# A change to a kernel

A Trainium2 kernel in Tile for eight cores. Each change is traced through the code before it is run; then its result is given, and at the end why.

## The inputs

From the reference program:

~~~python
D_MODEL = 1024
BATCH = 1
SEQ = 1024
DEPTH = 1
DEC_BATCH = 1
DEC_SEQ = 256
PAST_LEN = 128
GRID_W = 64
N_HEADS = 8
HEAD_DIM = 64
ATTN_WIDTH = N_HEADS * HEAD_DIM
CONV_WIDTH = D_MODEL - ATTN_WIDTH
WIN_H_MAX = 8
WIN_W = 16
Q_COL_BLOCK = 16
K_COL_BLOCK = Q_COL_BLOCK + WIN_W
D_FF = 2816
PROJ_WIDTH = 3 * ATTN_WIDTH + 3 * CONV_WIDTH + 2 * D_MODEL
DEEPNORM_ALPHA = (2 * DEPTH) ** 0.25
DEEPNORM_BETA = (8 * DEPTH) ** -0.25
LN_EPS = 1e-5
kernel_name = 'hybrid_natten_shortconv_deepnorm_encoder'
_first_inputs = setup_float32
_narrow_inputs = setup_float32
~~~

The reference program's inputs, by name, type and shape, before any split over the cores:

~~~text
x_prompt: bfloat16 [1, 1024, 1024]
x_sample: bfloat16 [1, 256, 1024]
w_in: bfloat16 [1, 1024, 5120]
b_in: bfloat16 [1, 5120]
attn_rpb: bfloat16 [1, 8, 15, 31]
sc_conv_w: bfloat16 [1, 3, 512]
sc_conv_b: bfloat16 [1, 512]
w_br_attn: bfloat16 [1, 512, 1024]
w_br_conv: bfloat16 [1, 512, 1024]
w_o: bfloat16 [1, 1024, 1024]
b_o: bfloat16 [1, 1024]
ln1_g: bfloat16 [1, 1024]
ln1_b: bfloat16 [1, 1024]
ffn_w_up: bfloat16 [1, 1024, 5632]
ffn_b_up: bfloat16 [1, 5632]
ffn_conv_w: bfloat16 [1, 3, 5632]
ffn_conv_b: bfloat16 [1, 5632]
ffn_w_down: bfloat16 [1, 2816, 1024]
ffn_b_down: bfloat16 [1, 1024]
ln2_g: bfloat16 [1, 1024]
ln2_b: bfloat16 [1, 1024]
~~~

## The kernel

This version passes the check below.

~~~python
import numpy as np
import concourse.bass as bass
from concourse import mybir
from concourse.masks import make_identity
BF = mybir.dt.bfloat16
F32 = mybir.dt.float32
OP = mybir.AluOpType
ACT = mybir.ActivationFunctionType
ALPHA = 2.0 ** 0.25
EPS = 1e-5
AXES = ("core_a", "core_b", "hbm")
NEG = -1e30
EARLY = 1
def input_shard_spec():
    return {
        "x_prompt": (None, AXES, None),
        "x_sample": (None, AXES, None),
        "attn_rpb": (None, AXES, None, None),
        "sc_conv_w": (None, None, AXES),
        "sc_conv_b": (None, AXES),
    }
def kernel(tc, ins, outs):
    nc = tc.nc
    pid = nc.partition_id()
    D = 1024
    KD = 8
    FF = 2816
    HT = 164
    xp = ins["x_prompt"][0]
    xs = ins["x_sample"][0]
    w_in = ins["w_in"][0]
    b_in = ins["b_in"][0]
    w_up = ins["ffn_w_up"][0]
    w_dn = ins["ffn_w_down"][0]
    qj = np.arange(64)
    js = np.clip(qj - 8, 0, 48)
    valid = (qj[None, :] >= js[:, None]) & (qj[None, :] < js[:, None] + 16)
    mask_np = np.where(valid, 0.0, NEG).astype(np.float32)
    mask_c = nc.inline_tensor(np.concatenate([mask_np, mask_np], 0), "attn_mask")
    pp = np.arange(128)
    tok_c = nc.inline_tensor(np.concatenate(
        [np.where(pp[:, None] % t == pp[None, :] % t, t / 128.0, 0.0) for t in (64, 32)], 1).astype(np.float32),
        "token_mean")
    edge_np = np.ones((8, 4), np.float32)
    edge_np[0, 0] = edge_np[0, 2] = 0.0
    edge_np[7, 1] = edge_np[7, 3] = 0.0
    edge_c = nc.inline_tensor(edge_np, "edge_mask")
    rpb_pad = nc.dram_tensor("rpb_pad", [64, 640], BF)
    from contextlib import ExitStack
    with ExitStack() as es:
        es.enter_context(tc.manual_schedule())
        P1 = es.enter_context(tc.sbuf_pool(name="p1", bufs=1))
        PE = es.enter_context(tc.sbuf_pool(name="pe", bufs=1))
        PW = es.enter_context(tc.sbuf_pool(name="pw", bufs=11))
        PR = es.enter_context(tc.sbuf_pool(name="pr", bufs=2))
        PH = es.enter_context(tc.sbuf_pool(name="ph", bufs=3))
        PS = es.enter_context(tc.psum_pool(name="ps", bufs=5))
        PT = es.enter_context(tc.psum_pool(name="pt", bufs=3))
        cursor = {"early": 0, "mid": 0, "late": 0}
        def shared(when, shape, dt, name):
            size = int(np.prod(shape[1:])) * (4 if dt == F32 else 2)
            off = cursor[when]
            cursor[when] = off + (size + 127) // 128 * 128
            return PE.tile(shape, dt, name=name, offset=off)
        def mm_bank():
            return PS.tile([128, 512], F32, name="mmb")
        def tr_bank(shape, dt):
            return PT.tile(shape, dt, name="trb")
        ident = P1.tile([128, 128], BF, name="ident")
        make_identity(nc, ident[:])
        ones = P1.tile([128, 128], BF, name="ones")
        nc.vector.memset(ones[:], 1.0 / D)
        half = P1.tile([128, 1], F32, name="half")
        nc.vector.memset(half[:], -0.5)
        ones_f = P1.tile([128, 1], F32, name="ones_f")
        nc.vector.memset(ones_f[:], 1.0)
        q = nc.gpsimd
        def wslot(shape):
            return PW.tile(shape, BF, name="wslot")
        xpn = shared("early", [128, D], BF, "xpn")
        xsn = shared("early", [32, D], BF, "xsn")
        rp = shared("early", [1, 640], BF, "rp")
        nc.vector.memset(rp[:], 0.0)
        nc.scalar.dma_start(out=rp[:, 64:529], in_=ins["attn_rpb"][0, 0].rearrange("d c -> (d c)").unsqueeze(0))
        maskt = shared("early", [128, 64], F32, "maskt")
        nc.scalar.dma_start(out=maskt[:], in_=mask_c[:, :])
        nc.sync.dma_start(out=xpn[:], in_=xp)
        nc.sync.dma_start(out=xsn[:], in_=xs)
        rows = [shared("early", [128, 128], BF, f"rows{i}") for i in range(4)]
        for r in rows[::-1]:
            nc.vector.memset(r[:], 0.0)
        rA = shared("early", [128, 10, KD, 64], BF, "rA")
        rB = shared("early", [128, 10, KD, 64], BF, "rB")
        rS = shared("early", [128, 10, KD, 32], BF, "rS")
        nc.vector.memset(rA[:, 9], 0.0)
        nc.vector.memset(rB[:, 0], 0.0)
        nc.vector.memset(rS[:, 0:10:9], 0.0)
        wq = shared("early", [128, KD, 3, 2, 64], BF, "wq")
        w_in_k = w_in.rearrange("(k p) c -> p k c", p=128)
        for i in range(3):
            for h in range(2):
                nc.sync.dma_start(out=wq[:, :, i, h, :],
                                  in_=w_in_k[:, :, bass.ds(pid * 64 + (3 * h + i) * 512, 64)])
        Ts = shared("early", [128, 16, 64], BF, "Ts")
        Tn = shared("early", [128, 8, 64], BF, "Tn")
        for h in range(2):
            q.dma_start(out=rows[3][0:6, 64 * h:64 * h + 64],
                        in_=b_in[0:3072].rearrange("(g c) -> g c", g=6)[:, bass.ds(pid * 64, 64)])
        q.dma_start(out=rows[3][6:9, 64:128], in_=ins["sc_conv_w"][0])
        q.dma_start(out=rows[3][9:10, 64:128], in_=ins["sc_conv_b"][:, :])
        nc.scalar.dma_start(out=rpb_pad[:, :], in_=rp[:].unsqueeze(1).to_broadcast([1, 64, 640]))
        skew = bass.AP(rpb_pad, 79, [[639, 64], [31, 15], [1, 64]])
        nc.scalar.dma_start(out=Ts[0:64, 0:15, :], in_=skew)
        nc.scalar.dma_start(out=Ts[64:128, 1:16, :], in_=skew)
        dummy = P1.tile([128, 4], F32, name="dummy")
        nc.scalar.activation(dummy[:, 0:1], half[:], ACT.Exp)
        junk = P1.tile([128, 512], BF, name="junk")
        nc.vector.memset(junk[:], 0.0)
        def warm(n):
            pb = mm_bank()
            for _ in range(n):
                nc.tensor.matmul(pb[:], lhsT=junk[:, 0:128], rhs=junk[:], start=True, stop=True)
        sxA = P1.tile([128, KD, 64], BF, name="sxA")
        sxB = P1.tile([128, KD, 64], BF, name="sxB")
        sxS = P1.tile([128, KD, 32], BF, name="sxS")
        xo = P1.tile([128, KD, HT], BF, name="xo")
        pieces = [(rA[:, 1:9], sxA), (rB[:, 1:9], sxB), (rS[:, 1:9], sxS)]
        with tc.collective(replica_groups=[list(range(8))], shared_outs=[p_[0] for p_ in pieces], sems=3) as cc:
            warm(3)
            tb = tr_bank([128, KD, 128], BF)
            for k in range(KD):
                nc.tensor.transpose(tb[:, k, :], xpn[:, k * 128:(k + 1) * 128], ident[:])
            nc.vector.tensor_copy(sxA[:], tb[:, :, 0:64])
            nc.vector.tensor_copy(sxB[:], tb[:, :, 64:128])
            tbs = tr_bank([128, KD, 32], BF)
            for k in range(KD):
                nc.tensor.transpose(tbs[:, k, :], xsn[:, k * 128:(k + 1) * 128], ident[0:32, 0:32])
            nc.vector.tensor_copy(sxS[:], tbs[:])
            incs = [cc.remote_dma_broadcast_einops(d, s_[:], remote_sem=sem, repeat="R p k t -> S p R k t")
                    for (d, s_), sem in zip(pieces, cc.sems)]
            for (d, s_), sem, inc in zip(pieces, cc.sems, incs):
                cc.wait_inc(sem, inc, acquire=[d])
        nc.vector.tensor_copy(xo[:, :, 1:65], sxA[:])
        nc.vector.tensor_copy(xo[:, :, 65:129], sxB[:])
        nc.vector.tensor_copy(xo[:, :, 131:163], sxS[:])
        cw = ins["ffn_conv_w"][0]
        def rowload(tile, r0, n, src):
            q.dma_start(out=tile[r0:r0 + n, :], in_=src.rearrange("(n c) -> n c", c=128))
        rowload(rows[0], 88, 16, b_in[3072:5120])
        rowload(rows[0], 104, 8, ins["b_o"][0])
        rowload(rows[0], 112, 8, ins["ln1_g"][0])
        rowload(rows[0], 120, 8, ins["ln1_b"][0])
        rowload(rows[0], 0, 44, ins["ffn_b_up"][0])
        rowload(rows[0], 44, 44, cw[0])
        rowload(rows[1], 0, 44, cw[1])
        rowload(rows[1], 44, 44, cw[2])
        rowload(rows[2], 0, 44, ins["ffn_conv_b"][0])
        rowload(rows[2], 44, 8, ins["ffn_b_down"][0])
        def after_arrival(dma):
            tc.add_manual_dep(dma.ins, arrived.ins.name, mybir.DependencyInfo(
                mybir.DependencyClass.Sync, mybir.DependencyReason.DATA), reason="the all-gather goes first")
        pv = nc.vector.partition_id()
        arrived = nc.vector.tensor_copy(
            xo[:, :, 129:130], rA[:, bass.ds(pv + 2, 1), :, 0:1].rearrange("p r k t -> p (r k) t"))
        edge = P1.tile([128, 4], F32, name="edge")
        smalls = [(edge[:], edge_c[bass.ds(pid, 1), :].to_broadcast([128, 4]))]
        tok = P1.tile([128, 256], F32, name="tok")
        smalls.append((tok[:], tok_c[:, :]))
        g2 = [P1.tile([128, n], BF, name=f"g2{n}") for n in (512, 256)]
        b2 = [P1.tile([128, n], BF, name=f"b2{n}") for n in (512, 256)]
        for ts, src in ((g2, ins["ln2_g"][:, :]), (b2, ins["ln2_b"][:, :])):
            for t, n in zip(ts, (512, 256)):
                tk = n // 8
                for j in range(D // n):
                    smalls.append((t[tk * j:tk * j + tk, :], src[:, n * j:n * j + n].to_broadcast([tk, n])))
        def small():
            if smalls:
                o_, i_ = smalls.pop(0)
                nc.sync.dma_start(out=o_, in_=i_)
        wg = []
        for s in range(4):
            w = wslot([128, KD, 512])
            dma = nc.sync.dma_start(out=w[:], in_=w_in_k[:, :, 3072 + s * 512:3072 + (s + 1) * 512])
            if s == 0:
                after_arrival(dma)
            wg.append(w)
        wbr = []
        wba = ins["w_br_attn"][0].rearrange("(r p) c -> p r c", p=64)
        wbc = ins["w_br_conv"][0].rearrange("(r p) c -> p r c", p=64)
        for s in range(2):
            w = wslot([128, 8, 512])
            nc.sync.dma_start(out=w[0:64], in_=wba[:, :, s * 512:(s + 1) * 512])
            nc.sync.dma_start(out=w[64:128], in_=wbc[:, :, s * 512:(s + 1) * 512])
            small()
            wbr.append(w)
        wo = []
        w_o_k = ins["w_o"][0].rearrange("(k p) c -> p k c", p=128)
        for s in range(2):
            w = wslot([128, KD, 512])
            nc.sync.dma_start(out=w[:], in_=w_o_k[:, :, s * 512:(s + 1) * 512])
            small()
            wo.append(w)
        wu = []
        w_up_k = w_up.rearrange("(k p) c -> p k c", p=128)
        wd = []
        w_dn_k = w_dn.rearrange("(k p) c -> p k c", p=128)
        def load_up(ss, after=None):
            for s in ss:
                w = wslot([128, KD, 512])
                for h in range(2):
                    dma = nc.sync.dma_start(out=w[:, :, 256 * h:256 * h + 256],
                                            in_=w_up_k[:, :, FF * h + s * 256:FF * h + (s + 1) * 256])
                    if after is not None:
                        tc.add_manual_dep(dma.ins, after.ins.name, mybir.DependencyInfo(
                            mybir.DependencyClass.Sync, mybir.DependencyReason.DATA), reason="the all-to-all goes first")
                        after = None
                small()
                wu.append(w)
        def load_down():
            for s in range(6):
                n = 4 if s < 5 else 2
                w = wslot([128, 4, D])
                nc.sync.dma_start(out=w[:, 0:n, :], in_=w_dn_k[:, 4 * s:4 * s + n, :])
                wd.append(w)
        load_up(range(EARLY))
        warm(18)
        cols = P1.tile([128, 512], F32, name="cols")
        def columns(i):
            tb = tr_bank([128, 128], BF)
            nc.tensor.transpose(tb[:], rows[i][:], ident[:])
            nc.vector.tensor_copy(cols[:, i * 128:(i + 1) * 128], tb[:])
        c_bup, c_w0, c_bg, c_bo, c_g1, c_b1 = 0, 44, 88, 104, 112, 120
        c_w1, c_w2, c_qkv, c_sc = 128, 172, 384, 390
        c_cb, c_bd = 256, 300
        def col(c):
            return cols[:, c:c + 1]
        qb = P1.tile([128, 4], F32, name="qb")
        nc.vector.memset(qb[0:64, 3:4], 0.125)
        nc.vector.memset(qb[64:128, 3:4], 1.0)
        NT = 1280
        qkv = [shared("early", [128, NT], BF, f"qkv{i}") for i in range(3)]
        z = shared("early", [128, 1284], BF, "z")
        za = shared("mid", [128, 1284], BF, "za")
        for c0 in (0, 1025, 1026, 1283):
            nc.gpsimd.memset(z[64:128, c0:c0 + 1], 0.0)
        def part(ap, c):
            if c == 2:
                return ap[:, 1024:1280].rearrange("p (r t) -> p r t", t=32)
            return ap[:, 0:1024].rearrange("p (r h t) -> p r h t", h=2, t=64)[:, :, c, :]
        for c in range(3):
            src = (rA, rB, rS)[c]
            n = 512 if c < 2 else 256
            for i in range(3):
                pb = mm_bank()
                for k in range(KD):
                    nc.tensor.matmul(pb[:, 0:n], lhsT=wq[:, k, i].rearrange("p h c -> p (h c)"),
                                     rhs=src[:, 1:9, k, :], start=k == 0, stop=k == KD - 1)
                if c == 0 and i == 0:
                    columns(3)
                    nc.vector.tensor_scalar(qb[0:64, 0:1], cols[0:64, c_qkv:c_qkv + 1], 0.125, None, OP.mult)
                    nc.vector.tensor_copy(qb[0:64, 1:3], cols[0:64, c_qkv + 1:c_qkv + 3])
                    nc.vector.tensor_copy(qb[64:128, 0:3], cols[64:128, c_qkv + 3:c_qkv + 6])
                dst = part(qkv[i], c)
                sp = pb[:, 0:n].rearrange("p (r t) -> p r t", r=8)
                if i == 0:
                    nc.scalar.activation(dst, sp, ACT.Identity, bias=qb[:, 0:1], scale=qb[:, 3:4])
                elif i == 1:
                    nc.vector.tensor_scalar(dst, sp, qb[:, 1:2], None, OP.add)
                else:
                    nc.scalar.activation(dst, sp, ACT.Identity, bias=qb[:, 2:3])
            if c == 0:
                for h, n0 in ((0, 0), (1, 1)):
                    hp = slice(64 * h, 64 * h + 64)
                    mk = maskt[hp].unsqueeze(1)
                    nc.vector.tensor_tensor(Ts[hp, n0:n0 + 15], Ts[hp, n0:n0 + 15], mk.to_broadcast([64, 15, 64]), OP.add)
                    nc.vector.memset(Ts[hp, 15 * (1 - h)], 0.0)
                    nc.vector.tensor_copy(Tn[hp], Ts[hp, 3 + n0:11 + n0])
            if c == 1:
                nc.vector.tensor_copy(xo[:, :, 0:1], rB[:, bass.ds(pv, 1), :, 63:64].rearrange("p r k t -> p (r k) t"))
            if c == 2:
                nc.vector.tensor_copy(xo[:, :, 130:131], rS[:, bass.ds(pv, 1), :, 31:32].rearrange("p r k t -> p (r k) t"))
                nc.vector.tensor_copy(xo[:, :, 163:164], rS[:, bass.ds(pv + 2, 1), :, 0:1].rearrange("p r k t -> p (r k) t"))
            if c == 1:
                nc.vector.tensor_tensor(z[64:128, 1:1025], qkv[0][64:128, 0:1024], qkv[2][64:128, 0:1024], OP.mult)
        nc.vector.tensor_tensor(z[64:128, 1027:1283], qkv[0][64:128, 1024:1280], qkv[2][64:128, 1024:1280], OP.mult)
        qT, kT, vT = (t[0:64] for t in qkv)
        gbT = qkv[1][64:128]
        send = P1.tile([128, 8, HT], BF, name="send")
        recv = P1.tile([128, 8, HT], BF, name="recv")
        a2a = ExitStack()
        cc = a2a.enter_context(tc.collective(replica_groups=[list(range(8))], shared_outs=[recv[:]], sems=1))
        nc.gpsimd.memset(send[:, 0, 0:1], 0.0)
        nc.gpsimd.memset(send[:, 7, 129:130], 0.0)
        nc.gpsimd.memset(send[:, 0, 130:131], 0.0)
        nc.gpsimd.memset(send[:, 7, 163:164], 0.0)
        cs = lambda i: cols[64:128, c_sc + i:c_sc + i + 1]
        zb, ze = z[64:128], za[64:128, 1:1283]
        gp_ = nc.gpsimd
        gp_.tensor_scalar(ze, zb[:, 1:1283], cs(1), cs(3), OP.mult, OP.add)
        zt = shared("early", [128, 1284], BF, "zt")[64:128, 1:1283]
        for tap in (0, 2):
            gp_.tensor_scalar(zt, zb[:, tap:tap + 1282], cs(tap), None, OP.mult)
            gp_.tensor_tensor(ze, ze, zt, OP.add)
        gp_.tensor_tensor(send[64:128, :, 1:129], za[64:128, 1:1025].rearrange("p (s t) -> p s t", t=128),
                          gbT[:, 0:1024].rearrange("p (s t) -> p s t", t=128), OP.mult)
        gp_.tensor_tensor(send[64:128, :, 131:163], za[64:128, 1027:1283].rearrange("p (s t) -> p s t", t=32),
                          gbT[:, 1024:1280].rearrange("p (s t) -> p s t", t=32), OP.mult)
        def halos(eng, p0):
            s = send[p0:p0 + 64]
            eng.tensor_copy(s[:, 0:7, 129:130], s[:, 1:8, 1:2])
            eng.tensor_copy(s[:, 1:8, 0:1], s[:, 0:7, 128:129])
            eng.tensor_copy(s[:, 0:7, 163:164], s[:, 1:8, 131:132])
            eng.tensor_copy(s[:, 1:8, 130:131], s[:, 0:7, 162:163])
        halos(gp_, 64)
        st = P1.tile([128, 40], F32, name="st")
        gh = P1.tile([128, 16], F32, name="gh")
        tg = P1.tile([128, 16, HT], F32, name="tg")
        gates = iter(range(16))
        def gate():
            m = next(gates, None)
            if m is None:
                return
            pb = mm_bank()
            w = wg[m // 4]
            for k in range(KD):
                nc.tensor.matmul(pb[:, 0:HT], lhsT=w[:, k, (m % 4) * 128:(m % 4) * 128 + 128],
                                 rhs=xo[:, k, :], start=k == 0, stop=k == KD - 1)
            nc.scalar.activation(tg[:, m, :], pb[:, 0:HT], ACT.Tanh, bias=gh[:, m:m + 1], scale=0.5)
        Vn = shared("early", [128, 17, 64], BF, "Vn")
        groups = [(0, [128 * j for j in range(8)]), (8, [128 * j + 64 for j in range(7)]),
                  (15, [1024, 1152])]
        def v_group(base, offs):
            tb = tr_bank([128, 8, 64], BF)
            for j, o in enumerate(offs):
                nc.tensor.transpose(tb[:, j, :], vT[:, o:o + 128], ident[0:64, 0:64])
            nc.vector.tensor_copy(Vn[:, base:base + len(offs), :], tb[:, 0:len(offs), :])
        xa = P1.tile([128, KD, HT], F32, name="xa")
        blocks = [(r, r + 1, True) for r in range(0, 16, 2)] + [(r, r + 1, False) for r in range(0, 4, 2)]
        state = {}
        def scores(n):
            i0, i1, prompt = blocks[n]
            nk = 512 if prompt else 256
            win = [min(max(i - 4, 0), 8) if prompt else 0 for i in (i0, i1)]
            tb0 = 0 if prompt else 1024
            bases = [w - i + 7 for w, i in zip(win, (i0, i1))]
            if bases[0] == bases[1]:
                assert bases[0] == 3
                table = Tn[:, 0:nk // 64, :]
            else:
                table = Ts[:, bases[0]:bases[0] + nk // 64, :]
            sb = mm_bank()
            for h, i in enumerate((i0, i1)):
                k0 = tb0 + 64 * win[h]
                nc.tensor.matmul(sb[64 * h:64 * h + 64, 0:nk], lhsT=qT[:, tb0 + 64 * i:tb0 + 64 * i + 64],
                                 rhs=kT[:, k0:k0 + nk], start=True, stop=True)
            s1 = PR.tile([128, 512], F32, name="s1")
            nm = st[:, 4 * n:4 * n + 1]
            nc.vector.tensor_tensor_reduce(s1[:, 0:nk], sb[:, 0:nk], table.rearrange("p a b -> p (a b)"),
                                           -1.0, 3e38, OP.add, OP.min, nm)
            pr = PR.tile([128, 512], BF, name="pr")
            sm = st[:, 4 * n + 1:4 * n + 2]
            nc.scalar.activation(pr[:, 0:nk], s1[:, 0:nk], ACT.Exp, bias=nm, scale=-1.0, accum_out=sm)
            state[n] = (win, nk, pr, sm)
        def normed(n):
            win, nk, pr, sm = state[n]
            rs = st[:, 4 * n + 2:4 * n + 3]
            nc.vector.reciprocal(rs, sm)
            pn = PR.tile([128, 512], BF, name="pn")
            nc.vector.tensor_scalar(pn[:, 0:nk], pr[:, 0:nk], rs, None, OP.mult)
            state[n] = (win, nk, pn)
        def turned(n):
            win, nk, pn = state[n]
            tb = tr_bank([128, 4, 128], BF)
            nch = nk // 128
            for c in range(nch):
                nc.tensor.transpose(tb[:, c, :], pn[:, c * 128:(c + 1) * 128], ident[:])
            pT = PR.tile([128, 4, 128], BF, name="pT")
            nc.vector.tensor_copy(pT[:, 0:nch, :], tb[:, 0:nch, :])
            state[n] = (win, nch, pT)
        def values(n):
            win, nch, pT = state.pop(n)
            i0, i1, prompt = blocks[n]
            yb = tr_bank([64, 128], F32)
            for h in range(2):
                for c in range(nch):
                    if not prompt:
                        vi = 15 + c
                    elif win[h] % 2 == 0:
                        vi = win[h] // 2 + c
                    else:
                        vi = 8 + (win[h] - 1) // 2 + c
                    nc.tensor.matmul(yb[:, 64 * h:64 * h + 64], lhsT=Vn[:, vi, :],
                                     rhs=pT[:, c, 64 * h:64 * h + 64], start=c == 0, stop=c == nch - 1)
            if prompt:
                nc.scalar.copy(send[0:64, i0 // 2, 1:129], yb[:])
            else:
                s0 = 4 * (i0 // 2)
                nc.scalar.copy(send[0:64, s0:s0 + 4, 131:163], yb[:].rearrange("p (s t) -> p s t", t=32))
        nb = len(blocks)
        for i in range(nb + 3):
            if i < nb:
                scores(i)
            if 1 <= i <= nb:
                normed(i - 1)
            if i < 3:
                v_group(*groups[i])
            if i in (1, 7, 8):
                columns((1, 7, 8).index(i))
            if i == 1:
                nc.vector.tensor_scalar(gh[:], cols[:, c_bg:c_bg + 16], 0.5, None, OP.mult)
            if i >= 1:
                gate()
            if i == 4:
                for k in range(KD):
                    nc.gpsimd.tensor_scalar(xa[:, k, :], xo[:, k, :], ALPHA, col(c_bo + k), OP.mult, OP.add)
            if 2 <= i < nb + 2:
                turned(i - 2)
            if i >= 3:
                values(i - 3)
        halos(nc.vector, 0)
        (rsem,) = cc.sems
        inc = cc.remote_dma_broadcast_einops(recv[:], send[:], remote_sem=rsem, rearrange="R p S t -> S p R t")
        cc.wait_inc(rsem, inc, acquire=[recv[:]])
        a2a.close()
        for _ in range(16):
            gate()
        mT = shared("late", [128, KD, HT], BF, "mT")
        for m in range(8):
            pa = mm_bank()
            pc = mm_bank()
            w = wbr[m // 4]
            ms = slice((m % 4) * 128, (m % 4) * 128 + 128)
            for r in range(8):
                mm = nc.tensor.matmul(pa[:, 0:HT], lhsT=w[0:64, r, ms], rhs=recv[0:64, r, :], start=r == 0, stop=r == 7)
                nc.tensor.matmul(pc[:, 0:HT], lhsT=w[64:128, r, ms], rhs=recv[64:128, r, :], start=r == 0, stop=r == 7)
                if m == 0 and r == 0:
                    load_up(range(EARLY, 11), mm)
                    load_down()
            m1 = PR.tile([128, HT], F32, name="m1")
            m2 = PR.tile([128, HT], F32, name="m2")
            nc.vector.scalar_tensor_tensor(m1[:], tg[:, m, :], 1.0, pa[:, 0:HT], OP.add, OP.mult)
            nc.vector.scalar_tensor_tensor(m2[:], tg[:, 8 + m, :], 1.0, pc[:, 0:HT], OP.add, OP.mult)
            nc.gpsimd.tensor_tensor(mT[:, m, :], m1[:], m2[:], OP.add)
        bup = cols[:, c_bup:c_bup + 44]
        w0 = cols[:, c_w0:c_w0 + 44]
        w2 = cols[:, c_w2:c_w2 + 44]
        vmin = shared("late", [128, HT], F32, "vmin")
        b1m = shared("late", [128, HT], BF, "b1m")
        cbias = shared("late", [128, 3, 44], F32, "cbias")
        ed = shared("late", [128, 44, 4], F32, "ed")
        ag = P1.tile([128, 16], F32, name="ag")
        em = P1.tile([128, 4], F32, name="em")
        def conv_constants():
            gp_.tensor_scalar(em[:], edge[:], -1.0, 1.0, OP.mult, OP.add)
            gp_.memset(vmin[:], EPS)
            gp_.memset(b1m[:], 1.0)
            for c0, st_, e0 in ((0, 163, 0), (129, 1, 1)):
                e1 = slice(e0, 4 if e0 == 0 else 3, 3 if e0 == 0 else 1)
                cc_ = slice(c0, c0 + st_ + 1, st_)
                gp_.tensor_scalar(vmin[:, cc_], em[:, e1], 1e36, EPS, OP.mult, OP.add)
                gp_.tensor_copy(b1m[:, cc_], edge[:, e1])
            gp_.tensor_scalar(b1m[:], b1m[:], col(c_b1), None, OP.mult)
            gp_.tensor_tensor(cbias[:, 0, :], bup, w0, OP.mult)
            gp_.tensor_tensor(cbias[:, 1, :], bup, w2, OP.mult)
            gp_.tensor_tensor(cbias[:, 2, :], bup, cols[:, c_w1:c_w1 + 44], OP.mult)
            gp_.tensor_tensor(cbias[:, 2, :], cbias[:, 2, :], cols[:, c_cb:c_cb + 44], OP.add)
            for i in range(2):
                gp_.tensor_tensor(cbias[:, 2, :], cbias[:, 2, :], cbias[:, i, :], OP.add)
            for i, side in ((0, 0), (1, 1), (2, 0), (3, 1)):
                gp_.tensor_scalar(ed[:, :, i], cbias[:, side, :], em[:, i:i + 1], None, OP.mult)
            gp_.tensor_scalar(ag[:, 0:8], cols[:, c_g1:c_g1 + 8], ALPHA, None, OP.mult)
            gp_.tensor_scalar(ag[:, 8:16], cols[:, c_b1:c_b1 + 8], ALPHA, None, OP.mult)
            gp_.tensor_tensor(ag[:, 8:16], ag[:, 8:16], cols[:, c_bd:c_bd + 8], OP.add)
        conv_constants()
        y = shared("late", [128, KD, HT], BF, "y")
        ysq = shared("late", [128, KD, HT], BF, "ysq")
        pm = tr_bank([128, 512], F32)
        pq = tr_bank([128, 512], F32)
        nc.scalar.activation(dummy[:, 1:2], tg[:, 15, 0:1], ACT.Square)
        nc.scalar.activation(dummy[:, 2:3], dummy[:, 1:2], ACT.Sqrt)
        def mixed(pb, m):
            nc.vector.scalar_tensor_tensor(y[:, m, :], pb[:, 0:HT], 0.5, xa[:, m, :], OP.mult, OP.add)
            nc.scalar.activation(ysq[:, m, :], y[:, m, :], ACT.Square)
        def stats(k):
            nc.tensor.matmul(pm[:, 0:HT], lhsT=ones[:], rhs=y[:, k, :], start=k == 0, stop=k == KD - 1)
            nc.tensor.matmul(pq[:, 0:HT], lhsT=ones[:], rhs=ysq[:, k, :], start=k == 0, stop=k == KD - 1)
        pbs = [mm_bank() for _ in range(4)]
        for k in range(KD):
            for m in range(4):
                nc.tensor.matmul(pbs[m][:, 0:HT], lhsT=wo[0][:, k, m * 128:m * 128 + 128],
                                 rhs=mT[:, k, :], start=k == 0, stop=k == KD - 1)
        for m in range(4):
            mixed(pbs[m], m)
        for m in range(4, 8):
            pb = mm_bank()
            for k in range(KD):
                nc.tensor.matmul(pb[:, 0:HT], lhsT=wo[1][:, k, (m % 4) * 128:(m % 4) * 128 + 128],
                                 rhs=mT[:, k, :], start=k == 0, stop=k == KD - 1)
            mixed(pb, m)
            if m >= 5:
                for k in range(2 * (m - 5), 2 * (m - 4)):
                    stats(k)
        stats(6)
        stats(7)
        msq = shared("late", [128, HT], F32, "msq")
        var = shared("late", [128, HT], F32, "var")
        rstd = shared("late", [128, HT], BF, "rstd")
        nmr = shared("late", [128, HT], BF, "nmr")
        nc.scalar.activation(msq[:], pm[:, 0:HT], ACT.Square)
        nc.vector.scalar_tensor_tensor(var[:], pq[:, 0:HT], EPS, msq[:], OP.add, OP.subtract)
        warm(12)
        nc.vector.tensor_tensor(var[:], var[:], vmin[:], OP.max)
        nc.vector.reciprocal(var[:], var[:])
        nc.scalar.activation(rstd[:], var[:], ACT.Sqrt)
        nc.vector.tensor_tensor(nmr[:], pm[:, 0:HT], rstd[:], OP.mult)
        x1 = shared("late", [128, KD, HT], BF, "x1")
        xa1 = shared("late", [128, KD, HT], BF, "xa1")
        for k in range(KD):
            nc.vector.tensor_tensor(y[:, k, :], y[:, k, :], rstd[:], OP.mult)
            nc.vector.tensor_tensor(y[:, k, :], y[:, k, :], nmr[:], OP.subtract)
            if k == 0:
                nc.vector.scalar_tensor_tensor(x1[:, k, :], y[:, k, :], col(c_g1 + k), b1m[:], OP.mult, OP.add)
                continue
            if k in (3, 6):
                nc.vector.tensor_scalar(x1[:, k, :], y[:, k, :], col(c_g1 + k), col(c_b1 + k), OP.mult, OP.add)
            else:
                nc.scalar.activation(x1[:, k, :], y[:, k, :], ACT.Identity, bias=col(c_b1 + k), scale=col(c_g1 + k))
            gp_.tensor_tensor(x1[:, k, 129:131], x1[:, k, 129:131], edge[:, 1:3], OP.mult)
            gp_.tensor_tensor(x1[:, k, 0:164:163], x1[:, k, 0:164:163], edge[:, 0:4:3], OP.mult)
        nc.scalar.activation(dummy[:, 3:4], var[:, 0:1], ACT.Gelu_apprx_tanh)
        hT = shared("late", [128, 22, 162], BF, "hT")
        live = {}
        def up(m, banks, outer=None):
            w, mi = wu[m // 2], m % 2
            for gv in range(2):
                for k in range(KD) if outer is None else [outer]:
                    nc.tensor.matmul(banks[gv], lhsT=w[:, k, gv * 256 + mi * 128:gv * 256 + mi * 128 + 128],
                                     rhs=x1[:, k, :], start=k == 0, stop=k == KD - 1)
        def taps(m, banks):
            u1 = PH.tile([128, 2, 162], BF, name="u1")
            for gv in range(2):
                c = m + 22 * gv
                nc.scalar.activation(u1[:, gv, :], banks[gv][:, 1:163], ACT.Identity,
                                     bias=cbias[:, 2, c:c + 1], scale=col(c_w1 + c))
            e = ed[:, m:m + 23:22, :]
            for c0, st_, e0 in ((0, 130, 0), (127, 34, 1)):
                sl = u1[:, :, c0:c0 + st_ + 1:st_]
                gp_.tensor_tensor(sl, sl, e[:, :, e0:4:2], OP.subtract)
            live[m] = (banks, u1)
        def other_taps(m):
            banks, u1 = live[m]
            ac = PR.tile([128, 2, 162], BF, name="ac")
            h = PH.tile([128, 2, 162], BF, name="hh")
            for gv in range(2):
                c = m + 22 * gv
                nc.vector.scalar_tensor_tensor(ac[:, gv, :], banks[gv][:, 0:162], col(c_w0 + c), u1[:, gv, :],
                                               OP.mult, OP.add)
                nc.vector.scalar_tensor_tensor(h[:, gv, :], banks[gv][:, 2:164], col(c_w2 + c), ac[:, gv, :],
                                               OP.mult, OP.add)
            live[m] = h
        def glu(m):
            h = live.pop(m)
            gl = PR.tile([128, 162], BF, name="gl")
            nc.scalar.activation(gl[:], h[:, 0, :], ACT.Gelu_apprx_tanh)
            gp_.tensor_tensor(hT[:, m, :], gl[:], h[:, 1, :], OP.mult)
        first = [[mm_bank()[:, 0:HT] for _ in range(2)] for _ in range(2)]
        for k in range(KD):
            for m in range(2):
                up(m, first[m], k)
        for m in range(22 + 2):
            if m < 22:
                if m < 2:
                    banks = first[m]
                else:
                    b = mm_bank()
                    banks = [b[:, 0:HT], b[:, 256:256 + HT]]
                    up(m, banks)
                taps(m, banks)
            if 1 <= m < 23:
                other_taps(m - 1)
            if m >= 2:
                glu(m - 2)
            if 4 <= m < 4 + KD:
                for k in (m - 4,):
                    gp_.tensor_scalar(xa1[:, k, :], y[:, k, :], ag[:, k:k + 1], ag[:, 8 + k:9 + k], OP.mult, OP.add)
        o0 = outs[0][0].rearrange("(r b t) c -> t r b c", b=2, t=64)
        o1 = outs[1][0].rearrange("(r t) c -> t r c", t=32)
        groups = [(0, 64, 512, 0), (64, 64, 512, 0), (130, 32, 256, 1)]
        accs = []
        for t0, tk, n, v in groups:
            acc = tr_bank([128, n], F32)
            per = n // 128
            for k in range(KD):
                j = k // per
                nc.tensor.matmul(acc[tk * j:tk * j + tk, (k % per) * 128:(k % per) * 128 + 128],
                                 lhsT=xa1[:, k, t0 + 1:t0 + 1 + tk], rhs=ident[:],
                                 start=k % per == 0, stop=False, tile_position=(0, tk * j))
            accs.append(acc)
        outp = [wslot([128, 8, n]) for _, _, n, _ in groups]
        mvs = []
        def down(gi, ks):
            t0, tk, n, v = groups[gi]
            for k in ks:
                for j in range(D // n):
                    nc.tensor.matmul(accs[gi][tk * j:tk * j + tk, :], lhsT=hT[:, k, t0:t0 + tk],
                                     rhs=wd[k // 4][:, k % 4, j * n:(j + 1) * n],
                                     start=False, stop=k == 21, tile_position=(0, tk * j))
        epsm = P1.tile([128, 2], F32, name="epsm")
        gp_.memset(epsm[:, 0:1], 0.0)
        gp_.memset(epsm[:, 1:2], EPS)
        def moments(gi):
            bs = PH.tile([128, 6], F32, name="bs")
            mv = PH.tile([128, 2], F32, name="mv")
            nc.vector.bn_stats(bs[:], accs[gi][:])
            nc.vector.bn_aggr(mv[:], bs[:])
            nc.vector.scalar_tensor_tensor(mv[:, 1:2], mv[:, 0:1], mv[:, 0:1], mv[:, 1:2], OP.mult, OP.add)
            mvs.append(mv)
        def pooled(gi):
            t0, tk, n, v = groups[gi]
            sq = PH.tile([128, 8], F32, name="sq")
            pst = mm_bank()
            w = tok[:, 128 * v:128 * v + 128]
            nc.tensor.matmul(pst[:, 0:2], lhsT=w, rhs=epsm[:], start=True, stop=False)
            nc.tensor.matmul(pst[:, 0:2], lhsT=w, rhs=mvs[gi][:], start=False, stop=True)
            nc.vector.tensor_copy(sq[:, 0:2], pst[:, 0:2])
            nc.vector.scalar_tensor_tensor(sq[:, 2:3], sq[:, 0:1], sq[:, 0:1], sq[:, 1:2], OP.mult, OP.subtract)
            nc.vector.tensor_scalar(sq[:, 3:4], sq[:, 2:3], -1.0, EPS, OP.mult, OP.max)
            gp_.tensor_tensor(sq[:, 4:5], sq[:, 3:4], half[:], OP.pow)
            return sq
        def finish(gi, sq):
            t0, tk, n, v = groups[gi]
            t1 = shared("late", [128, n], F32, f"ln{gi}")
            nc.vector.scalar_tensor_tensor(t1[:], accs[gi][:], sq[:, 0:1], g2[v][:], OP.subtract, OP.mult)
            o = shared("late", [128, n], BF, f"o{gi}")
            nc.vector.scalar_tensor_tensor(o[:], t1[:], sq[:, 4:5], b2[v][:], OP.mult, OP.add)
            return cc.remote_dma_broadcast_einops(outp[gi][:], o[:], remote_sem=cc.sems[gi], repeat="R p c -> S p R c")
        with tc.collective(replica_groups=[list(range(8))], shared_outs=[g_[:] for g_ in outp], sems=3) as cc:
            incs = []
            down(0, range(22))
            moments(0)
            down(1, range(6))
            incs.append(finish(0, pooled(0)))
            down(1, range(6, 22))
            moments(1)
            down(2, range(10))
            sq = pooled(1)
            down(2, range(10, 22))
            incs.append(finish(1, sq))
            moments(2)
            incs.append(finish(2, pooled(2)))
            for g_, sem, inc in zip(outp, cc.sems, incs):
                cc.wait_inc(sem, inc, acquire=[g_[:]])
        for gi, (t0, tk, n, v) in enumerate(groups):
            for j in range(D // n):
                cs_ = slice(j * n, j * n + n)
                dst = o1[:, :, cs_] if v else o0[:, :, gi, cs_]
                (nc.sync if j % 2 else nc.scalar).dma_start(out=dst, in_=outp[gi][tk * j:tk * j + tk])
~~~

## The check

Each version is built for the chip and then run in the instruction-level simulator with its race detector on. The run must end, and the outputs must be finite and agree with the reference within bounds. A version can fail by a data race, a semaphore race, a deadlock, NaN or inf, wrong values, a read of memory that it has not written, or a refusal by the build. The simulator fills memory that was never written with NaN and refuses most reads of bytes that still belong to an earlier tile. Tile gives a tile its slot at its first write; tiles of one tag take their slots in the order in which the code first writes them, while other ready work may be reordered; a deadlock over slots is found when the kernel is built.

## Change 1, to the kernel above

~~~diff
--- before.py
+++ after.py
@@ -1,6 +1,7 @@
 import numpy as np
 import concourse.bass as bass
 from concourse import mybir
+from concourse.libnrt import PhysicalAddress, get_dma_mask_from_physical, logical_to_physical_core_id
 from concourse.masks import make_identity
 BF = mybir.dt.bfloat16
 F32 = mybir.dt.float32
@@ -19,6 +20,10 @@
         "sc_conv_w": (None, None, AXES),
         "sc_conv_b": (None, AXES),
     }
+def to_rank0(arm):
+    rank = arm.logical % 8
+    phys = [logical_to_physical_core_id(arm.logical - rank + r, arm.node_id_4 & 1, trn_type="TRN2") for r in range(8)]
+    return rank, PhysicalAddress.from_phys(phys[0]), [get_dma_mask_from_physical(p, phys[0]) for p in phys]
 def kernel(tc, ins, outs):
     nc = tc.nc
     pid = nc.partition_id()
@@ -633,23 +638,25 @@
             nc.vector.scalar_tensor_tensor(t1[:], accs[gi][:], sq[:, 0:1], g2[v][:], OP.subtract, OP.mult)
             o = shared("late", [128, n], BF, f"o{gi}")
             nc.vector.scalar_tensor_tensor(o[:], t1[:], sq[:, 4:5], b2[v][:], OP.mult, OP.add)
-            return cc.remote_dma_broadcast_einops(outp[gi][:], o[:], remote_sem=cc.sems[gi], repeat="R p c -> S p R c")
+            for arm in tc.SwitchCoreId([mybir.EngineType.Pool], n=256):
+                rank, dst, masks = to_rank0(arm)
+                cc.remote_dma(outp[gi][:, rank, :], o[:], remote_sem=cc.sems[gi], pid=dst.pnc, routing_id=dst.rid,
+                              dma_engine_mask=masks[rank])
+                if rank == 0:
+                    cc.wait_inc(cc.sems[gi], sum(bin(m).count("1") for m in masks), acquire=[outp[gi][:]])
         with tc.collective(replica_groups=[list(range(8))], shared_outs=[g_[:] for g_ in outp], sems=3) as cc:
-            incs = []
             down(0, range(22))
             moments(0)
             down(1, range(6))
-            incs.append(finish(0, pooled(0)))
+            finish(0, pooled(0))
             down(1, range(6, 22))
             moments(1)
             down(2, range(10))
             sq = pooled(1)
             down(2, range(10, 22))
-            incs.append(finish(1, sq))
+            finish(1, sq)
             moments(2)
-            incs.append(finish(2, pooled(2)))
-            for g_, sem, inc in zip(outp, cc.sems, incs):
-                cc.wait_inc(sem, inc, acquire=[g_[:]])
+            finish(2, pooled(2))
         for gi, (t0, tk, n, v) in enumerate(groups):
             for j in range(D // n):
                 cs_ = slice(j * n, j * n + n)
~~~

### Trace

1. The diff, hunk by hunk.
 - The import hunk adds `PhysicalAddress`, `get_dma_mask_from_physical` and `logical_to_physical_core_id`.
 - `to_rank0(arm)` returns the rank, the physical address of rank 0, and eight DMA masks.
 - `finish` loses the broadcast `repeat="R p c -> S p R c"`. It gains a 256-arm Pool switch with one `cc.remote_dma` into `outp[gi][:, rank, :]`, and a wait under `if rank == 0`.
 - The last collective loses `incs` and the three unconditional `cc.wait_inc(sem, inc, acquire=[g_[:]])` calls.
 - The final output loop is unchanged.

2. Shapes. For `gi` 0 and 1, `outp[gi]` is [128, 8, 512] BF, and `o` is [128, 512] BF. `outp[gi][:, rank, :]` is [128, 512], equal to `o`. For `gi` 2 both sides have 256 columns. The dtypes agree, and both ends are SBUF, so no PSUM operand is given to a DMA. Ranks 0, 3 and 7 write planes 0, 3 and 7, which are disjoint. The shape question closes on `outp = [wslot([128, 8, n]) for _, _, n, _ in groups]`.

3. Core selection. `rank = arm.logical % 8`, and `phys` starts from the logical id `arm.logical - rank`. For logical 0 the logical ids passed are 0..7, for logical 3 they are also 0..7, and for 255 they are 248..255 with rank 7. `phys[0]` is always the group's first core, which matches `replica_groups=[list(range(8))]` for the run's group. The helper bodies are left out, so the meaning of `node_id_4 & 1` and of the routing id is not settled here.

4. Semaphore count. Rank r sends once per group with `masks[r]`, aimed at `cc.sems[gi]` on rank 0. Rank 0 waits for `sum(bin(m).count("1") for m in masks)`, one count per engine bit over all eight senders, its own send included. If each engine posts one increment, the total is met only after all eight planes land. The Trainium skill's DMA page says that a semaphore counts participating engines, and that only the full count means the data has landed. That agrees with a sum over masks, though the increments of this remote call are not printed. The three groups use `sems=3` with index `gi`, so one group's increments cannot fill another group's wait.

5. Does the early wait on Pool close a cycle? On rank 0, Pool now waits for group 0 before `pooled(1)` can run its `gp_.tensor_tensor(sq[:, 4:5], ..., OP.pow)`. Group 0 needs the other seven cores to reach `finish(0, ...)`. None of those seven has the `cc.wait_inc` in its arm, since it is under `if rank == 0`. Group 1 and group 2 repeat this. Rank 0's own send stands before its wait in the arm. The earlier exchanges, the all-gather and the all-to-all, have been consumed by then. Rank 0 is delayed, not locked. Closed by the order `cc.remote_dma(...)` then `cc.wait_inc(...)`.

6. Source lifetime. `o` is a `shared("late", ...)` tile with its own cursor offset, and `t1` has another. No later line writes `o0`, `o1` or `o2` of the shared region, so a send that is still reading meets no overwrite inside the kernel. Closed by `cursor[when] = off + (size + 127) // 128 * 128`.

7. Are rank 0's slots free when peers write? `outp` shares the `wslot` tag with the weights. First writes by tag: `wg` 4, `wbr` 2, `wo` 2, `wu` 11, `wd` 6, which is 25, then three `outp` tiles with indices 25, 26 and 27. With 11 slots, index 25 follows index 14, 26 follows 15, and 27 follows 16. Indices 8 to 18 are `wu[0..10]`, so the predecessors are `wu[6]`, `wu[7]` and `wu[8]`. Their last readers are the `up(m, banks)` matmuls with m up to 17, before `down`. The `shared_outs` list still names all three tiles, as before, so the collective's admission of remote writers is unchanged. No new race is visible on rank 0.

8. Who writes `outp` on ranks 1 to 7? In the old text, `repeat="R p c -> S p R c"` put every sender's piece on every receiver. In the new text the only writer is `cc.remote_dma(outp[gi][:, rank, :], o[:], ..., pid=dst.pnc, ...)`, and `dst` is made from `phys[0]` in every arm. On rank 3, three transfers leave for rank 0 and none arrives. Even rank 3's own plane 3 is written remotely and not locally. So ranks 1 to 7 hold no result byte in any of the three tiles.

9. Does any line keep ranks 1 to 7 from reading those tiles? The final loop is `(nc.sync if j % 2 else nc.scalar).dma_start(out=dst, in_=outp[gi][tk * j:tk * j + tk])`. It stands outside the switch and has no rank condition. For `gi` 0, j = 0 reads partitions 0..63 and j = 1 reads 64..127. For `gi` 2, j runs 0..3 over 32 partitions each. All eight cores issue all eight transfers.

10. What would those reads meet? On ranks 1 to 7 the bytes physically last held `wu[6]`, `wu[7]` and `wu[8]`, loaded weights. On these cores no write of `outp` happens. The check refuses most reads of bytes that still belong to an earlier tile, and reports a read of unwritten memory. The removed `acquire=[g_[:]]` was the claim of landed data on every core, and now only rank 0 executes one.

11. Could the read be tolerated? If entering the collective through `shared_outs` counts as a claim on every core, the bytes may read as stale finite weights. If in addition only rank 0's output is compared, the run would end well. The name `to_rank0` suggests that intent. Neither the claim nor the choice of compared core is printed, so this remains a real possibility without a line to rest on.

12. Weighing. Shapes, plane disjointness, semaphore sums and the Pool order close. The fault is certain on every schedule: seven cores export `outp` tiles that nothing has written there. The first symptom expected is the refused read in the final output DMAs. Wrong values would come second if the read were allowed and those cores compared. Passing needs both unseen tolerances of step 11. Forecast: a read of memory not written or still holding another tile's data.

Verdict before the run: it reads memory that it has not written, or goes out of bounds (chance of passing: 39 in 100).

### Result

The version read memory that it had not written, or went out of bounds.

~~~text
concourse.bass_interp.WorkerFailure: Worker process crashed during simulation: 2 (exit code 1), 3 (exit code 1), 5 (exit code 1), 7 (exit code 1), 8 (exit code 1)
Worker 2 raised RuntimeError: Attempt to read data for sbuf tensor wslot_2050 (id: 236) accessed memory that's potentially conflicting with
- wslot_918 (line 84, id: 106)
(The other workers' errors are in this exception's `raised`, and on stderr.)
~~~

## Trying a fix

Steps 8 to 10 found this. Worker 2's refused read of `wslot_2050`, still `wslot_918`'s bytes, is likely the final output loop reading an `outp` tile no send fills there. Only rank 0 receives planes, so only rank 0 may export them.

~~~diff
--- before.py
+++ after.py
@@ -658,7 +658,9 @@
             moments(2)
             finish(2, pooled(2))
-        for gi, (t0, tk, n, v) in enumerate(groups):
-            for j in range(D // n):
-                cs_ = slice(j * n, j * n + n)
-                dst = o1[:, :, cs_] if v else o0[:, :, gi, cs_]
-                (nc.sync if j % 2 else nc.scalar).dma_start(out=dst, in_=outp[gi][tk * j:tk * j + tk])
+        for arm in tc.SwitchCoreId([mybir.EngineType.Pool], n=256):
+            if arm.logical % 8 == 0:
+                for gi, (t0, tk, n, v) in enumerate(groups):
+                    for j in range(D // n):
+                        cs_ = slice(j * n, j * n + n)
+                        dst = o1[:, :, cs_] if v else o0[:, :, gi, cs_]
+                        nc.gpsimd.dma_start(out=dst, in_=outp[gi][tk * j:tk * j + tk])
~~~

The stores now run only in arms of rank 0, whose three tiles are filled by all eight senders, and they follow the joins, so they wait for the largest announced counts. They are issued from Pool because the switch names Pool. The new risks are arms that hold no instruction, and output buffers that stay unwritten on ranks 1 to 7: if the check compares every core, NaN will show next. That second risk is large. Chance of passing: 52 in 100.

The patched version passed the check.

The run confirms that rank 0's eight stores suffice and that arms without instructions build. The forecast's NaN did not show, so outputs left unwritten on ranks 1 to 7 evidently do not count. The patched version was not run on a chip. The patch cures the fault: the seven cores no longer read the tiles. It gives up issuing stores from `nc.sync` and `nc.scalar`; whether the move to Pool was needed was not tested.

## Why change 1 failed

The rule is the stated check: most reads of bytes that still belong to an earlier tile are refused. Before the change, `repeat="R p c -> S p R c"` protected the final reads by filling all eight planes on every core. The message prints neither the reading line nor a rank. The patch bears the cause out: it takes the final reads off ranks 1 to 7, changes only the issuing engine on rank 0, and passes. In the failing version ranks 1 to 7 would, on a chip (not run), export stale weights. Rank 0's planes do not depend on that, so by the code its own output would be unharmed.

The trace in hindsight. The forecast was right, and steps 8 to 10 decided it.

Step 5 is false in "Pool now waits for group 0 before `pooled(1)` can run": by default `cc.wait_inc` declares a count and holds no engine itself; later accesses of `outp[gi]` wait for it. After the switch joins, the arms without the count are padded up to it, so on ranks 1 to 7 those accesses are held for no arrival, and rank 0's Pool is not delayed either. The conclusion of no deadlock survives. Step 10's "now only rank 0 executes one" is false in the same way: it declares one and executes none.

The recounts agree: 25 `wslot` tiles before `outp`, predecessors `wu[6]` to `wu[8]`, eight output transfers per core.

Step 11 guessed at two tolerances. The first result settles one: `shared_outs` does not make the bytes readable. The patched version shows the other: it passes although ranks 1 to 7 store no output, so those outputs are not needed.

To carry over. When a broadcast to every core becomes a send to one core, check each core's later reads of the receive tile, and find a local or arriving write for every core that still executes them.
